# A change to a kernel

A Trainium2 kernel in Tile. Each change is traced through the code before it is run; then its result is given, and at the end why.

## The inputs

From the reference program:

~~~python
D_MODEL = 1024
BATCH = 1
SEQ = 1024
DEPTH = 2
CHUNK = 64
N_AB = (DEPTH + 1) // 2
N_C = DEPTH // 2
RMS_EPS = 1e-6
RG_WIDTH = D_MODEL
RG_BLOCKS = 16
RG_BLOCK = RG_WIDTH // RG_BLOCKS
RG_CONV = 4
RG_C = 8.0
HG_HEADS = 8
HG_DK = D_MODEL // HG_HEADS
HG_DV = D_MODEL // HG_HEADS
HG_KW = HG_HEADS * HG_DK
HG_VW = HG_HEADS * HG_DV
AB_SPLITS = (RG_WIDTH, RG_WIDTH, HG_KW, HG_KW, HG_VW, HG_VW)
AB_IN = sum(AB_SPLITS)
AB_OUT = RG_WIDTH + HG_VW
RW_HEAD = 64
RW_HEADS = D_MODEL // RW_HEAD
RW_WIDTH = RW_HEADS * RW_HEAD
RW_DECAY_LORA = 64
RW_AAA_LORA = 64
RW_GN_EPS = 64e-5
kernel_name = "hybrid_rglru_hgrn2_rwkv7_trunk"
_first_inputs = setup_inputs
_narrow_inputs = setup_inputs
~~~

The reference program's inputs, by name, type and shape:

~~~text
x: float32 [1, 1024, 1024]
pre_norm: float32 [2, 1024]
post_norm: float32 [2, 1024]
ab_w_in: float32 [1, 1024, 6144]
ab_w_out: float32 [1, 2048, 1024]
rg_conv_w: float32 [1, 4, 1024]
rg_conv_b: float32 [1, 1024]
rg_w_a: float32 [1, 16, 64, 64]
rg_b_a: float32 [1, 1024]
rg_w_x: float32 [1, 16, 64, 64]
rg_b_x: float32 [1, 1024]
rg_lambda: float32 [1, 1024]
hg_lower_bounds: float32 [3, 1024]
hg_out_norm: float32 [1, 128]
rw_mu: float32 [1, 6, 1024]
rw_w_in: float32 [1, 4, 1024, 1024]
rw_w_out: float32 [1, 1024, 1024]
rw_w0: float32 [1, 1024]
rw_w1: float32 [1, 1024, 64]
rw_w2: float32 [1, 64, 1024]
rw_a0: float32 [1, 1024]
rw_a1: float32 [1, 1024, 64]
rw_a2: float32 [1, 64, 1024]
rw_k_k: float32 [1, 1024]
rw_k_a: float32 [1, 1024]
rw_r_k: float32 [1, 16, 64]
rw_ln_w: float32 [1, 1024]
rw_ln_b: float32 [1, 1024]
~~~

## The kernel

This version passes the check below. Parts that the changes do not touch are left out, as marked.

~~~python
from contextlib import ExitStack
import concourse.bass as bass
import concourse.tile as tile
from concourse import mybir
from concourse.masks import make_identity
F32 = mybir.dt.float32
F32R = mybir.dt.float32r
U8 = mybir.dt.uint8
AF = mybir.ActivationFunctionType
ALU = mybir.AluOpType
AX = mybir.AxisListType
PSUM = bass.MemoryType.PSUM
DRAM = bass.MemoryType.DRAM
P = 128
S = 1024
D = 1024
KT = D // P
HALF = 512
EPS = 1e-6
GN_EPS = 64e-5
KAPPA = 0.6065306597126334
VECS = ["pre0", "pre1", "cw0", "cw1", "cw2", "cw3", "cb", "ba", "bx", "lam", "lb0", "lb1", "lb2",
        "mu0", "mu1", "mu2", "mu3", "mu4", "mu5", "w0", "a0", "kk", "ka", "rk"]
VIDX = {n: i * KT for i, n in enumerate(VECS)}
NV = len(VECS) * KT
class Steps:
    def __init__(self, gen, parts):
        self.gen, self.parts = gen, parts
    def __next__(self):
        return next(self.gen)
class Net:
    def __init__(self, tc, ctx, a, out):
        self.tc, self.nc, self.ctx, self.a, self.out = tc, tc.nc, ctx, a, out
        self.const = ctx.enter_context(tc.tile_pool(name="const", bufs=1))
        self.dram = ctx.enter_context(tc.tile_pool(name="dram", bufs=1, space=DRAM))
        self.psx = ExitStack()
        self.psd = self.psx.enter_context(self.pool("psd", 4, space=PSUM))
        self.pss = self.psx.enter_context(self.pool("pss", 4, space=PSUM))
        self.dps = lambda: self.psd.tile([P, HALF], F32, name="mm")
        self.consts()
        self.mgd = self.dram.tile([2 * KT, P, S], F32, name="mgd")
        self.x1d = self.dram.tile([S, D], F32, name="x1d")
# ... lines 43 to 59 left out
    def pool(self, name, bufs, **kw):
        return self.tc.tile_pool(name=name, bufs=bufs, reuse_waits="tile", **kw)
    def consts(self):
        nc, c = self.nc, self.const
        self.ident = c.tile([P, P], F32, name="ident")
        make_identity(nc, self.ident)
        self.vec = c.tile([P, NV], F32, name="vec")
        nc.sync.dma_start(out=self.vec, in_=self.a["vec"])
        self.mhalf = c.tile([P, 64], F32, name="mhalf")
        nc.vector.memset(self.mhalf, -0.5)
        self.gnorm = c.tile([P, 1], F32, name="gnorm")
        nc.sync.dma_start(out=self.gnorm, in_=self.a["gnorm"])
    def v(self, name, e):
        i = VIDX[name] + e
        return self.vec[:, i:i + 1]
    def mask_from(self, pool, tmp, name, shape, conds):
# ... lines 76 to 79 left out
        m = tmp.tile([P, n], F32, name="mask_f")
# ... lines 81 to 87 left out
        u = pool.tile([P, n], U8, name=name)
        nc.vector.tensor_copy(u, m)
        return u
    def weights(self, cx, name, units, bufs):
        self.wp = cx.enter_context(self.pool(name, bufs))
        self.order, self.ahead = list(units), None
    def load_unit(self):
        nc, i = self.nc, self.order.pop(0)
        parts = []
        for h in range(2):
            w = self.wp.tile([P, 1024], F32, name="w", bufs=2)
            nc.gpsimd.dma_start(out=w, in_=self.a["W"][i, :, h * 1024:(h + 1) * 1024])
            hi = self.wp.tile([P, 1024], F32R, name="wh")
            nc.scalar.copy(hi, w)
            lo = self.wp.tile([P, 1024], F32R, name="wl")
            nc.gpsimd.tensor_sub(lo, w, hi.bitcast(F32))
            parts.append((hi, lo))
        return parts
    def unit(self):
        w = self.ahead or self.load_unit()
        self.ahead = self.load_unit() if self.order else None
        return w
    def split(self, x, hi, lo, eng=None):
        self.nc.scalar.copy(hi, x)
        (eng or self.nc.vector).tensor_sub(lo, x, hi.bitcast(F32))
    def dense_t2(self, w, e, uh, ul, th):
        nc = self.nc
        ps = self.psd.tile([P, HALF], F32, name="mm")
# ... lines 116 to 125 left out
    def dense_t(self, *args):
        g = self.dense_t2(*args)
        try:
            while True:
                next(g)
        except StopIteration as e:
            return e.value
    def dense_n(self, w, uh, ul, tt):
        nc = self.nc
        ps = self.dps()[:, 0:256]
        sl = slice(tt % 4 * P, (tt % 4 + 1) * P)
        for k in range(KT):
            a, b = uh[tt // 4][k][:, sl], ul[tt // 4][k][:, sl]
            c = slice(k % 4 * 256, (k % 4 + 1) * 256)
            h, l = w[k // 4][0][:, c], w[k // 4][1][:, c]
            nc.tensor.matmul(ps, lhsT=a, rhs=h, start=(k == 0), stop=False)
            nc.tensor.matmul(ps, lhsT=a, rhs=l, start=False, stop=False)
            nc.tensor.matmul(ps, lhsT=b, rhs=h, start=False, stop=(k == KT - 1))
        return ps
    def rstd(self, pool, ss, n, scale, eps):
        nc = self.nc
        r = pool.tile([P, n], F32, name="rstd")
        nc.gpsimd.tensor_scalar(r, ss, scale, eps, ALU.mult, ALU.add)
        nc.gpsimd.tensor_tensor(r, r, self.mhalf[:, 0:n], ALU.pow)
        return r
    def rstd2(self, pool, ss, n, scale, eps):
        nc = self.nc
        v, r, t = (pool.tile([P, n], F32, name=f"{k}{n}") for k in ("rv", "rr", "rt"))
        nc.vector.tensor_scalar(v, ss, scale, eps, ALU.mult, ALU.add)
        nc.scalar.activation(r, v, AF.Sqrt)
        nc.vector.reciprocal(r, r)
        nc.vector.tensor_mul(t, r, r)
        nc.vector.scalar_tensor_tensor(t, t, -0.5, v, ALU.mult, ALU.mult)
        nc.vector.scalar_tensor_tensor(r, t, 1.5, r, ALU.add, ALU.mult)
        return r
    def norm_rows(self, pool, x, sq):
        nc = self.nc
        ss = pool.tile([P, 1], F32, name="ss")
        nc.scalar.activation(sq, x, AF.Square, accum_out=ss)
        return self.rstd(pool, ss, 1, 1.0 / D, EPS)
    def layer0(self):
        tc, nc, a = self.tc, self.nc, self.a
        with ExitStack() as cx:
# ... lines 169 to 171 left out
            u3 = lambda n: [up.tile([P, KT, HALF], F32R, name=n) for _ in range(2)]
            uh3, ul3 = u3("uh"), u3("ul")
            uh, ul = ([[t[:, k, :] for k in range(KT)] for t in u] for u in (uh3, ul3))
            with ExitStack() as c2:
                xp = c2.enter_context(self.pool("xp", 3))
                gain = xp.tile([P, D], F32, name="gain", bufs=1)
                for tt in range(8):
                    x = xp.tile([P, D], F32, name="x")
# ... lines 180 to 182 left out
                    sq = xp.tile([P, D], F32, name="sq", bufs=2)
# ... lines 184 to 186 left out
                    for kh in range(2):
                        ps = self.pss.tile([P, 4, P], F32, name="sm")
# ... lines 189 to 197 left out
    def hgrn(self, cx, uh, ul):
# ... lines 199 to 203 left out
        lb = c.tile([P, KT], F32, name="lb")
        olb = c.tile([P, KT], F32, name="olb")
        e = [c.tile([P, KT], F32, name=f"lbe{i}") for i in range(3)]
        l = [self.vec[:, VIDX[f"lb{i}"]:VIDX[f"lb{i}"] + KT] for i in range(3)]
        mx = c.tile([P, KT], F32, name="lbm")
# ... lines 209 to 220 left out
        for b in (1, 2, 4, 8, 16):
# ... lines 222 to 224 left out
            lev[b] = c.tile([P, 256], U8, name=f"m_l{b}")
# ... lines 226 to 228 left out
        def dense():
            for j in range(4):
                VG = []
                for name in ("V", "G"):
                    w = self.unit()
                    VG.append([big.tile([P, 4, 256], F32, name=name) for _ in range(2)])
                    for tt in range(8):
# ... lines 236 to 239 left out
                        else:
                            sg = hp.tile([P, 256], F32, name="sg")
# ... lines 242 to 247 left out
                for th in range(2):
                    tr = []
                    for hd in range(2):
                        hh = 2 * j + hd
                        pq = yield from self.dense_t2(wq, hd, uh, ul, th)
                        sg = hp.tile([P, HALF], F32, name="sgq")
                        nc.scalar.activation(sg, pq, AF.Sigmoid)
                        Q = hp.tile([P, HALF], F32, name="Q", bufs=4)
                        nc.vector.tensor_mul(Q, pq, sg)
                        pf = yield from self.dense_t2(wf, hd, uh, ul, th)
                        F = hp.tile([P, HALF], F32, name="F", bufs=4)
                        nc.scalar.activation(F, pf, AF.Sigmoid)
                        nc.vector.tensor_scalar(F, F, olb[:, hh:hh + 1], lb[:, hh:hh + 1], ALU.mult, ALU.add)
                        K = hp.tile([P, HALF], F32, name="K", bufs=4)
# ... lines 262 to 266 left out
        for _ in dense():
# ... lines 268 to 272 left out
    def advance(gens):
        try:
            next(gens[0])
        except StopIteration:
            gens.pop(0)
    def hgrn_half(self, hp, stp, th, tr, st, diag, lev):
        nc = self.nc
        ST, tot = [], []
        for Q, F, K, V, G, row in tr:
            S_ = hp.tile([P, 4, P], F32, name="ST", bufs=4)
            nc.gpsimd.memset(S_, 0.0)
            ps = self.pss.tile([P, 4, P], F32, name="sm")
# ... lines 285 to 292 left out
        for b in (1, 2, 4, 8, 16, 32, 64):
            n = 64 // b
            for i, (Q, F, K, V, G, row) in enumerate(tr):
                Qv = Q.rearrange("p (c n two b) -> p c n two b", c=4, two=2, b=b)
                ps = self.pss.tile([P, 4, 64], F32, name="sm")
# ... lines 298 to 317 left out
            for i, (Q, F, K, V, G, row) in enumerate(tr):
                N = 4 * n
# ... lines 320 to 326 left out
                nt = hp.tile([P, N], F32, name=f"tot{b}")
# ... lines 328 to 330 left out
        for i, (Q, F, K, V, G, row) in enumerate(tr):
            ps = self.pss.tile([P, 4, P], F32, name="sm")
            for c in range(4):
                nc.tensor.transpose(ps[:, c, :], K[:, c * P:(c + 1) * P], self.ident)
            KN = hp.tile([P, 4, P], F32, name="KN")
            nc.scalar.copy(KN, ps)
            pz = self.pss.tile([P, 4, P], F32, name="sm")
            for c in range(4):
                nc.tensor.matmul(pz[:, c, :], lhsT=KN[:, c, :], rhs=V[:, c, :], start=True, stop=True)
            po = self.pss.tile([P, 4, P], F32, name="sm")
            s = st[i]
            for c in range(4):
# ... lines 343 to 345 left out
                ns = stp.tile([P, P], F32, name=f"st{i}")
# ... lines 347 to 353 left out
            sq = hp.tile([P, 4, P], F32, name="sqo")
            nc.scalar.activation(sq, po, AF.Square)
            ms = hp.tile([P, 4], F32, name="ms")
            nc.vector.tensor_reduce(ms, sq, AX.X, ALU.add)
            r = self.rstd(hp, ms, 4, 1.0 / P, EPS)
            OG = sq
# ... lines 360 to 362 left out
            ps = self.pss.tile([P, 4, P], F32, name="sm")
            for c in range(4):
                nc.tensor.transpose(ps[:, c, :], OG[:, c, :], self.ident)
            M = hp.tile([P, HALF], F32, name="sgq")
            nc.scalar.mul(M, ps.rearrange("p c t -> p (c t)"), self.gnorm)
            nc.sync.dma_start(out=self.mgd[row, :, th * HALF:(th + 1) * HALF], in_=M)
    def rglru(self, cx, uh, ul):
# ... lines 370 to 372 left out
        t = [sp.tile([P, KT], F32, name=f"sp{i}") for i in range(4)]
# ... lines 374 to 386 left out
        cneg = c.tile([P, KT], F32, name="cneg")
        cpos = c.tile([P, KT], F32, name="cpos")
# ... lines 389 to 392 left out
        for nm in ("rg_w_a", "rg_w_x"):
            w = sp.tile([P, KT, P], F32, name="bd_" + nm)
# ... lines 395 to 400 left out
        for j in range(4):
# ... lines 402 to 404 left out
            for e2 in range(2):
                e = 2 * j + e2
                XP = rp.tile([P, 4 + S], F32, name="XP", bufs=2)
                nc.gpsimd.memset(XP[:, 0:4], 0.0)
                for th in range(2):
                    ps = self.dense_t(wx, e2, uh, ul, th)
                    nc.scalar.copy(XP[:, 4 + th * HALF:4 + (th + 1) * HALF], ps)
                    xc = rp.tile([P, HALF], F32, name="xc")
# ... lines 413 to 419 left out
                    for i, bn in ((0, "ba"), (1, "bx")):
                        ps = self.pss.tile([P, HALF], F32, name="sm")
                        nc.tensor.matmul(ps, lhsT=bd[i][:, e, :], rhs=xc, start=True, stop=True)
                        gt = rp.tile([P, HALF], F32, name=f"gate{i}")
# ... lines 424 to 427 left out
            for e2 in range(2):
                for th in range(2):
                    ps = self.dense_t(wg, e2, uh, ul, th)
                    sg = rp.tile([P, HALF], F32, name="sgr")
# ... lines 432 to 435 left out
            for e, th, xc, gr, gi in inst:
                T = rp.tile([P, HALF], F32, name="T")
                nc.scalar.activation(T, gr, AF.Tanh, scale=cpos[:, e:e + 1])
                nc.scalar.activation(gr, gr, AF.Exp, scale=cneg[:, e:e + 1])
                a2 = rp.tile([P, HALF], F32, name="a2")
# ... lines 441 to 445 left out
            for (e, th, xc, gr, gi), T, sg in zip(inst, Ws, gs):
                nc.scalar.activation(T, T, AF.Sqrt)
                nc.vector.tensor_mul(xc, xc, T)
                H = rp.tile([P, HALF], F32, name="H", bufs=2)
# ... lines 450 to 454 left out
    def out0(self, cx):
        tc, nc, a = self.tc, self.nc, self.a
        up = self.u1pool
        self.ut = [up.tile([P, 1 + S], F32, name="ut") for _ in range(KT)]
# ... lines 459 to 464 left out
        self.mt = rp
        post = rp.tile([P, D], F32, name="post", bufs=1)
        nc.sync.dma_start(out=post, in_=a["rows"][0:1, :].broadcast_to([P, D]))
        for th in range(2):
            mh, ml = {}, {}
            for kg in order:
                for k4 in range(4):
                    k = kg * 4 + k4
                    m = mp.tile([P, HALF], F32, name="m", bufs=2)
                    nc.sync.dma_start(out=m, in_=self.mgd[k, :, th * HALF:(th + 1) * HALF])
                    mh[k] = mp.tile([P, HALF], F32R, name="mh")
                    ml[k] = mp.tile([P, HALF], F32R, name="ml")
                    self.split(m, mh[k], ml[k])
            Y = [rp.tile([P, D], F32, name="Y", bufs=4) for _ in range(4)]
            for dh in range(2):
                ps = [self.psd.tile([P, HALF], F32, name="mm") for _ in range(4)]
# ... lines 481 to 494 left out
            for t4 in range(4):
                tt = th * 4 + t4
                y = Y[t4]
                x = rp.tile([P, D], F32, name="xr")
                nc.sync.dma_start(out=x, in_=a["x"][tt * P:(tt + 1) * P, :])
                sq = rp.tile([P, D], F32, name="sq1")
# ... lines 501 to 506 left out
            for k in range(KT):
                ps = self.pss.tile([P, HALF], F32, name="sm")
# ... lines 509 to 514 left out
    def mix(self, p, k, th, out):
        nc = self.nc
        o = 1 + th * HALF
        u, sh = self.ut[k][:, o:o + HALF], self.ut[k][:, o - 1:o - 1 + HALF]
        nc.scalar.mul(out, u, self.omu[:, p * KT + k:p * KT + k + 1])
        nc.vector.scalar_tensor_tensor(out, sh, self.v(f"mu{p}", k), out, ALU.mult, ALU.add)
    def mix_parts(self, mp, p, th, eng=None):
        parts = [], []
        def steps():
            for k in range(KT):
                for x, n in zip(parts, "hl"):
                    x.append(mp.tile([P, HALF], F32R, name=f"x{n}{th}"))
                m = self.mt.tile([P, HALF], F32, name="mix", bufs=2)
                self.mix(p, k, th, m)
                self.split(m, parts[0][k], parts[1][k], eng)
                yield
        return Steps(steps(), parts)
    def mixes(self, mp, p, th, eng=None):
        hi = [mp.tile([P, HALF], F32R, name=f"xh{th}") for _ in range(KT)]
        lo = [mp.tile([P, HALF], F32R, name=f"xl{th}") for _ in range(KT)]
        for k in range(KT):
            m = self.mt.tile([P, HALF], F32, name="mix", bufs=2)
            self.mix(p, k, th, m)
            self.split(m, hi[k], lo[k], eng)
        return hi, lo
    def layer1_consts(self):
        nc, c = self.nc, self.const
        self.egc = c.tile([P, 16, KT], F32, name="egc")
        self.bon = c.tile([P, 8, 2, KT], F32, name="bon")
        self.omu = c.tile([P, 6 * KT], F32, name="omu")
        mu0 = VIDX["mu0"]
        nc.vector.tensor_scalar(self.omu, self.vec[:, mu0:mu0 + 6 * KT], -1.0, 1.0, ALU.mult, ALU.add)
        cols = lambda n: self.vec[:, VIDX[n]:VIDX[n] + KT]
        self.hw0, self.ha0, self.hka, self.omka = (c.tile([P, KT], F32, name=n) for n in ("hw0", "ha0", "hka", "omka"))
        nc.vector.tensor_scalar(self.hw0, cols("w0"), 0.5, None, ALU.mult)
        nc.vector.tensor_scalar(self.ha0, cols("a0"), 0.5, None, ALU.mult)
        nc.vector.tensor_scalar(self.hka, cols("ka"), 0.5, None, ALU.mult)
        nc.vector.tensor_scalar(self.omka, cols("ka"), -0.5, 1.0, ALU.mult, ALU.add)
    def layer1_proj(self):
        tc, nc, a = self.tc, self.nc, self.a
        dt = lambda n, s: self.dram.tile(s, F32, name=n)
        self.rd = dt("rd", [KT, P, S])
        self.ard = dt("ard", [16, P, KT, P])
        self.bkd = dt("bkd", [16, P, KT, P])
        self.abd = dt("abd", [16, 32, 32, 32])
        self.a12d = dt("a12d", [16, 2, 32, KT, 32])
        self.xb = dt("xb", [8, 64, 16, 48])
        self.ytd = dt("ytd", [16, P, HALF])
        self.vd = dt("vd", [S, D])
        self.vbd = dt("vbd", [S, D])
        self.gd = dt("gd", [S, D])
        both = lambda x, y: ((x[0], y[0]), (x[1], y[1]))
        with ExitStack() as cx:
            self.weights(cx, "wp2", range(32, 48), 4)
            mp = cx.enter_context(self.pool("mx", KT))
            with ExitStack() as c2:
                lp = c2.enter_context(self.pool("lora", 1))
                l2 = lp.tile([P, D], F32, name="l2")
                nc.sync.dma_start(out=l2, in_=a["lora2"])
                LT = lp.tile([P, S], F32, name="LT")
                with ExitStack() as c3:
                    self.mt = c3.enter_context(self.pool("mt", 2))
                    l1 = self.mt.tile([P, KT, P], F32, name="l1", bufs=1)
                    nc.sync.dma_start(out=l1, in_=a["lora1"])
                    hi, lo = both(self.rmix, self.mixes(mp, 0, 1))
                    def receptance(w, j, th):
                        for e2 in range(2):
                            ps = self.dense_t(w, e2, hi, lo, th)
                            o = self.mt.tile([P, HALF], F32, name="r")
                            nc.scalar.copy(o, ps)
                            nc.sync.dma_start(out=self.rd[2 * j + e2, :, th * HALF:(th + 1) * HALF], in_=o)
# ... lines 586 to 590 left out
                    for th in range(2):
                        sl = slice(th * HALF, (th + 1) * HALF)
                        ps = [self.pss.tile([P, HALF], F32, name="sm") for _ in range(2)]
                        for k in range(KT):
                            for i in range(2):
                                r = slice(i * 64, (i + 1) * 64)
                                m = self.mt.tile([P, HALF], F32, name="mix")
# ... lines 598 to 609 left out
                with ExitStack() as c3:
                    kp = c3.enter_context(self.pool("kp", 2))
                    self.sel = kp.tile([P, 2], F32, name="sel", bufs=1)
                    nc.vector.memset(self.sel, 0.0)
                    nc.vector.memset(self.sel[0:64, 0:1], 1.0)
                    nc.vector.memset(self.sel[64:128, 1:2], 1.0)
                    rks = kp.tile([P, KT, 2], F32, name="rks", bufs=1)
# ... lines 617 to 620 left out
                    cst = kp.tile([P, 8, 64], F32, name="cst", bufs=1)
                    nc.gpsimd.memset(cst, 1.0)
                    nc.gpsimd.memset(cst[:, :, 0:1], 0.0)
                    self.rks, self.cst, self.LT, self.l2 = rks, cst, LT, l2
                    self.psd = c3.enter_context(self.pool("psd2", 3, space=PSUM))
                    self.pss = c3.enter_context(self.pool("pss2", 2, space=PSUM))
                    run = []
                    advance = lambda: [g for g in run if next(g, True) is None]
                    order = [(j, th) for j in range(2) for th in range(2)] + [(2, 0), (3, 0), (2, 1), (3, 1)]
                    w, self.mt = {}, kp
                    v0, v1 = (self.mix_parts(mp, 2, th, nc.gpsimd) for th in range(2))
                    for j, th in order:
                        if j not in w:
                            w[j] = self.unit()
                        for e2 in range(2):
                            e = 2 * j + e2
                            pk = self.dense_t(w[j], e2, hi, lo, th)
                            R = kp.tile([P, HALF], F32, name="R", bufs=3)
                            nc.sync.dma_start(out=R, in_=self.rd[e, :, th * HALF:(th + 1) * HALF])
                            run.append(self.prep(kp, e, th, pk, R))
                            run = advance()
                            if j > 1 and th == 1:
                                next(v0), next(v0)
                    vh, vl = both(v0.parts, v1.parts)
                    vw = self.unit()
                    for tt in range(4):
                        run = advance()
                        self.vpiece(vw, vh, vl, 0, tt)
                        next(v1), next(v1)
            self.chain_phase(cx, mp, vh, vl, vw)
    def vpiece(self, w, hi, lo, j, tt):
        nc = self.nc
        ps = self.dense_n(w, hi, lo, tt)
        rs, cs = slice(tt * P, (tt + 1) * P), slice(j * 256, (j + 1) * 256)
        o = self.mt.tile([P, 256], F32, name="vg", bufs=2)
        nc.scalar.copy(o, ps)
        nc.sync.dma_start(out=self.vd[rs, cs], in_=o)
        vb = self.mt.tile([P, 256], F32, name="vb", bufs=2)
        g4 = lambda x: x.rearrange("p (g v) -> p g v", v=64)
        b = self.bon[:, tt, j // 2, (j % 2) * 4:(j % 2) * 4 + 4]
        nc.gpsimd.tensor_mul(g4(vb), g4(o), b.rearrange("p (g o) -> p g o", o=1).broadcast_to([P, 4, 64]))
        nc.sync.dma_start(out=self.vbd[rs, cs], in_=vb)
    def gpiece(self, w, hi, lo, j, tt):
        nc = self.nc
        ps = self.dense_n(w, hi, lo, tt)
        rs, cs = slice(tt * P, (tt + 1) * P), slice(j * 256, (j + 1) * 256)
        o = self.mt.tile([P, 256], F32, name="vg", bufs=2)
        nc.scalar.activation(o, ps, AF.Sigmoid)
        nc.vector.tensor_mul(o, ps, o)
        nc.sync.dma_start(out=self.gd[rs, cs], in_=o)
    def chain_phase(self, cx, mp, hi, lo, w):
        nc, a = self.nc, self.a
        both = lambda x, y: ((x[0], y[0]), (x[1], y[1]))
        self.mp = mp
        self.psb = cx.enter_context(self.pool("psb", 1, space=PSUM))
        self.nd = 0
        def dps():
            self.nd += 1
            return self.bank("pd" if self.nd % 2 else "pe")
        self.dps = dps
        self.big = big = cx.enter_context(self.pool("cb", 1))
        self.cc = [cx.enter_context(self.pool("cc0", 1))]
        self.mt = cx.enter_context(self.pool("mt2", 2))
        ivx = ExitStack()
        self.iv = ivx.enter_context(self.pool("iv", 2))
        self.invert_consts()
        self.merges = []
        self.solves = [self.solve_pairs(i) for i in (0, 2, 4, 6)]
        self.SV, self.YTc, self.G, self.Y, self.yd = {}, {}, {}, {}, self.dram.tile([16, P, HALF], F32, name="yd")
        for j in range(4):
            w = self.unit() if j else w
            for tt in range(0 if j else 4, 8):
                self.vpiece(w, hi, lo, j, tt)
                self.background(4)
                if j == 3 and tt == 4:
                    g0 = self.mixes(mp, 3, 0, nc.gpsimd)
        g1 = self.mixes(mp, 3, 1, nc.gpsimd)
        self.u1ctx.close()
        self.cc.append(cx.enter_context(self.pool("cc1", 1, side="right")))
        hi, lo = both(g0, g1)
        self.chain_consts()
# ... lines 702 to 704 left out
        for _ in self.gram(0):
            pass
        self.dps = lambda: self.bank("po")
        def gates():
            for j in range(4):
                w = self.unit()
                for tt in range(8):
                    self.gpiece(w, hi, lo, j, tt)
                    yield
        def output():
            for tt in range(8):
                yield from self.project(tt)
        self.fill = gates()
        for ch in range(16):
            if ch == 8:
                while self.solves or self.merges:
                    self.background(8)
                ivx.close()
                self.gp = cx.enter_context(self.pool("gp", 2))
                self.output_consts()
                self.W = {}
# ... lines 726 to 734 left out
            for i, _ in enumerate(self.chain(ch)):
                self.background(6)
                next(gr, None)
                if ch > 0:
                    next(self.fill, None)
                if ch == 8 and i < 2:
                    self.norm(i)
                if ch == 8 or ch == 9 and i < 2:
                    self.output_weight(ch - 8, i) if ch == 8 else (self.output_weight(1, 2 * i), self.output_weight(1, 2 * i + 1))
            for _ in gr:
# ... lines 745 to 747 left out
        for _ in self.fill:
            pass
    def background(self, n):
        for _ in range(n):
            if not self.solves:
                break
            if next(self.solves[0], True) is not None:
                self.solves.pop(0)
        if self.merges and next(self.merges[0], True) is not None:
            self.merges.pop(0)
    def solve_pairs(self, i):
        for _ in zip(self.invert(i), self.invert(i + 1)):
            yield
        self.merges += [self.merge(ch) for ch in range(2 * i, 2 * i + 4)]
    def output_weight(self, dh, i):
        nc = self.nc
        w = self.wp.tile([P, 1024], F32, name="w", bufs=2)
        nc.gpsimd.dma_start(out=w, in_=self.a["W"][48 + i // 2 * 2 + dh, :, i % 2 * 1024:(i % 2 + 1) * 1024])
        for q in range(2):
            hi = self.mp.tile([P, HALF], F32R, name=f"xh{dh}")
            lo = self.mp.tile([P, HALF], F32R, name=f"xl{dh}")
            self.split(w[:, q * HALF:(q + 1) * HALF], hi, lo, nc.gpsimd)
            self.W[2 * i + q, dh] = hi, lo
    def prep(self, kp, e, th, pk, R):
        nc = self.nc
        LT, l2, rks, cst = self.LT, self.l2, self.rks, self.cst
        sl = slice(th * HALF, (th + 1) * HALF)
        cs = slice(th * 8, (th + 1) * 8)
        es = slice(e * P, (e + 1) * P)
        t = lambda n, **kw: kp.tile([P, HALF], F32, name=n, **kw)
        c3 = lambda x: x.rearrange("p (c t) -> p c t", t=64)
        pw = self.pss.tile([P, HALF], F32, name="l")
        nc.tensor.matmul(pw, lhsT=l2[0:64, es], rhs=LT[0:64, sl], start=True, stop=True)
        pa = self.pss.tile([P, HALF], F32, name="l")
        nc.tensor.matmul(pa, lhsT=l2[64:128, es], rhs=LT[64:128, sl], start=True, stop=True)
        KK, SQ = t("KK"), t("SQ")
        nc.scalar.activation(SQ, pk, AF.Square, scale=self.v("kk", e))
        SG, IC = t("SG"), t("IC", bufs=3)
# ... lines 786 to 788 left out
        pn = self.pss.tile([P, 4, 2], F32, name="n", bufs=1)
        for q in range(4):
            nc.tensor.matmul(pn[:, q, :], lhsT=SQ[:, q * P:(q + 1) * P], rhs=self.sel, start=True, stop=True)
        KP = t("KP")
        nc.scalar.activation(KP, IC, AF.Identity, scale=self.hka[:, e:e + 1], bias=self.omka[:, e:e + 1])
        GC = t("GC", bufs=3)
# ... lines 795 to 797 left out
        rn = kp.tile([P, 4, 2], F32, name="rn")
        nc.vector.tensor_scalar(rn, pn, 1e-24, None, ALU.max)
        nc.vector.reciprocal(rn, rn)
        E1 = kp.tile([P, 8, 65], F32, name="E1")
# ... lines 802 to 806 left out
        pr = self.pss.tile([P, HALF], F32, name="n", bufs=1)
# ... lines 808 to 812 left out
        BT = IC
        nc.vector.scalar_tensor_tensor(BT, IC, 0.5, E2, ALU.mult, ALU.mult)
        AR = kp.tile([P, 8, P], F32, name="AR", bufs=2)
        nc.vector.tensor_mul(AR[:, :, 64:128], c3(R), E1[:, :, 1:65])
        RK = R
# ... lines 818 to 824 left out
        ps = self.pss.tile([P, 8, 64], F32, name="s")
# ... lines 826 to 829 left out
        pb = self.pss.tile([P, 4, 2], F32, name="s")
# ... lines 831 to 833 left out
        AB = kp.tile([P, 8, 64], F32, name="AB")
# ... lines 835 to 847 left out
    def invert_consts(self):
        nc, iv = self.nc, self.iv
        self.YT = [iv.tile([P, KT, 64], F32, name=f"YT{i}", bufs=1) for i in range(2)]
        for t in self.YT:
            nc.gpsimd.memset(t, 0.0)
        self.YI = iv.tile([P, 8, 48], F32, name="YI", bufs=1)
        nc.gpsimd.memset(self.YI, 0.0)
        for d in range(2):
            for r in range(8):
                nc.gpsimd.memset(self.YI[64 * d:64 * d + 64, r, 8 * d + r:48:32], 1.0)
    def invert(self, cp):
        nc, iv = self.nc, self.iv
        BL = iv.tile([P, 1024], F32, name="BL")
        for d in range(2):
            nc.sync.dma_start(out=BL[64 * d:64 * d + 64],
                              in_=self.abd[2 * cp:2 * cp + 2].rearrange("c m s t -> (c m) (s t)"))
        nc.gpsimd.memset(BL[:, 0:1024:33], 1.0)
        YP = iv.tile([P, 8, 48], F32, name="YP")
        nc.gpsimd.tensor_copy(YP, self.YI)
        PR = iv.tile([P, 512], F32, name="PR")
        def fv(t, off, dims):
            return bass.AP(t.tensor, t.offset + off, [list(t.ap[0])] + dims)
        yield
        def solve(yo, nk, ao):
            for i in range(1, 16):
                n = i + 1
                kd = [[16, nk]] if nk > 1 else []
                k0 = [[0, nk]] if nk > 1 else []
                pr = fv(PR, 0, ([[8 * n, nk]] if nk > 1 else []) + [[n, 8], [1, n]])
                nc.vector.tensor_mul(pr, fv(YP, yo, kd + [[48, 8], [1, n]]),
                                     fv(BL, ao + i, k0 + [[0, 8], [32, n]]))
                yield
                nc.vector.tensor_reduce(fv(YP, yo + i, kd + [[48, 8]]), pr, AX.X, ALU.add)
                yield
        yield from solve(0, 1, 0)
        for q in range(4):
            pr = fv(PR, 0, [[256, 2], [16, 16], [1, 16]])
            nc.vector.tensor_mul(pr, fv(YP, q * 96, [[48, 2], [0, 16], [1, 16]]),
                                 fv(BL, 16, [[0, 2], [1, 16], [32, 16]]))
            yield
            nc.vector.tensor_reduce(YP[:, 2 * q:2 * q + 2, 16:32], pr, AX.X, ALU.add)
            yield
        yield from solve(16, 2, 528)
        for d in range(2):
            nc.sync.dma_start(out=self.xb[cp, :, 8 * d:8 * d + 8, :], in_=YP[64 * d:64 * d + 64])
        yield
    def merge(self, ch):
        nc, iv, cp = self.nc, self.iv, ch // 2
        YT = self.YT[ch % 2]
        for i in range(2):
# ... lines 898 to 903 left out
        A12 = iv.tile([P, KT, 32], F32, name="A12", bufs=1)
        for h in range(2):
            nc.sync.dma_start(out=A12[64 * h:64 * h + 32], in_=self.a12d[ch, h])
        yield
        X1 = iv.tile([P, KT, 32], F32, name="X1", bufs=1)
        F = iv.tile([P, KT, 32], F32, name="F", bufs=1)
        nc.vector.transpose(X1.rearrange("p e t -> p (e t)"), YT[:, :, 0:32])
        yield
        ps = self.bank("pi").rearrange("p (e t) -> p e t", t=64)
        for e in range(KT):
            for h in range(2):
                r, r2 = slice(64 * h, 64 * h + 32), slice(64 * h + 32, 64 * h + 64)
                nc.tensor.matmul(ps[r2, e, 0:32], lhsT=A12[r, e, :], rhs=X1[r, e, :], start=True, stop=True)
        for h in range(2):
            r2 = slice(64 * h + 32, 64 * h + 64)
            nc.scalar.copy(F[r2], ps[r2, :, 0:32])
        yield
        ps = self.bank("pi").rearrange("p (e t) -> p e t", t=64)
        for e in range(KT):
            for h in range(2):
                r, r2 = slice(64 * h, 64 * h + 32), slice(64 * h + 32, 64 * h + 64)
                nc.tensor.matmul(ps[r, e, 0:32], lhsT=F[r2, e, :], rhs=YT[r2, e, 32:64], start=True, stop=True)
        for h in range(2):
            r = slice(64 * h, 64 * h + 32)
            nc.scalar.copy(YT[r, :, 32:64], ps[r, :, 0:32])
        nc.sync.dma_start(out=self.ytd[ch], in_=YT.rearrange("p e t -> p (e t)"))
    def chain_consts(self):
        nc, big = self.nc, self.big
        gm = big.tile([P, P], F32, name="gm")
        for lo_, base in ((0, 0), (64, 64)):
            m = big.tile([P, P], F32, name="mask_g")
            mv = m.rearrange("p (a b) -> p a b", b=64)
            nc.gpsimd.memset(m, 1.0)
            nc.gpsimd.affine_select(out=mv, in_=mv, pattern=[[1, 2], [1, 64]], compare_op=ALU.is_ge, fill=0.0,
                                    base=base - 1, channel_multiplier=-1)
            nc.vector.tensor_copy(gm[lo_:lo_ + 64, :], m[lo_:lo_ + 64, :])
        self.gm = gm
    def output_consts(self):
        nc, a = self.nc, self.a
        rows = []
        for i in range(2):
            r = self.gp.tile([P, HALF], F32, name=f"ln{i}", bufs=1)
            for h in range(2):
                nc.sync.dma_start(out=r[64 * h:64 * h + 64], in_=a["ln"][i, h:h + 1, :].broadcast_to([64, HALF]))
            rows.append(r)
        self.lnw, self.lnb = rows
        self.post = self.gp.tile([P, D], F32, name="post1", bufs=1)
        nc.sync.dma_start(out=self.post, in_=a["rows"][1:2, :].broadcast_to([P, D]))
    BANKS = {"pg": ("g", 2), "pt": ("t", 1), "pq": ("t", 1), "pi": ("t", 1), "pc": ("c", 2), "py": ("y", 1),
             "po": ("o", 2), "pd": ("o", 2), "pe": ("g", 2)}
    def bank(self, name):
        tag, n = self.BANKS[name]
        return self.psb.tile([P, HALF], F32, name=name, tag=tag, bufs=n)
    def values(self, ch):
        nc = self.nc
        SV = self.SV[ch] = self.cc[ch % 2].tile([P, 2, KT, 64], F32, name="SV")
        for h in range(2):
            o = 64 - 64 * h
            nc.sync.dma_start(out=SV[o:o + 64, h].rearrange("p e v -> p (e v)"),
                              in_=self.vd[ch * 64:(ch + 1) * 64, h * HALF:(h + 1) * HALF])
        YT = self.YTc[ch] = self.cc[ch % 2].tile([P, KT, 64], F32, name="YTc")
        nc.sync.dma_start(out=YT.rearrange("p e t -> p (e t)"), in_=self.ytd[ch])
    def gram(self, ch):
        nc = self.nc
        GM = self.cc[ch % 2].tile([P, 2, KT, P], F32, name="GM")
        for h in range(2):
            hs = slice(64 * h, 64 * h + 64)
            nc.sync.dma_start(out=GM[hs, h], in_=self.ard[ch, hs])
        BK = self.big.tile([P, KT, P], F32, name="BK")
        nc.sync.dma_start(out=BK, in_=self.bkd[ch])
        RB = self.cc[ch % 2].tile([P, KT, 64], F32, name="RB")
        bc = lambda x, n: x.rearrange("p (o t) -> p o t", o=1).broadcast_to([n, 4, x.shape[-1]])
        yield
        for eg in range(2):
            ps = [self.bank("pg").rearrange("p (q t) -> p q t", t=P) for _ in range(2)]
            for q in range(4):
                for h in range(2):
                    hs = slice(64 * h, 64 * h + 64)
                    nc.tensor.matmul(ps[h][:, q, :], lhsT=BK[hs, eg * 4 + q, :], rhs=GM[hs, h, eg * 4 + q, :],
                                     start=True, stop=True)
            for h in range(2):
                es = slice(eg * 4, eg * 4 + 4)
                b, k = slice(64 * h, 64 * h + 64), slice(64 - 64 * h, 128 - 64 * h)
                nc.vector.tensor_mul(GM[k, h, es, :], ps[h][k], bc(self.gm[k, :], 64))
                nc.vector.tensor_mul(RB[b, es, :], ps[h][b, :, 64:128], bc(self.gm[b, 64:128], 64))
            yield
        BS = self.big.tile([P, KT, P], F32, name="BS")
        eg_ = self.egc[:, ch, :].rearrange("p (e o) -> p e o", o=1).broadcast_to([P, KT, P])
        nc.gpsimd.tensor_mul(BS, BK, eg_)
        NK = self.cc[ch % 2].tile([P, KT, P], F32, name="NK")
        for eg in range(2):
            ps = self.bank("pt").rearrange("p (q t) -> p q t", t=P)
            for q in range(4):
                nc.tensor.transpose(ps[:, q, :], BS[:, eg * 4 + q, :], self.ident)
            nc.scalar.copy(NK[:, eg * 4:eg * 4 + 4, :], ps)
        self.G[ch] = GM, RB, NK
    def chain(self, ch):
        nc = self.nc
        GM, RB, NK = self.G.pop(ch)
        SV, YT = self.SV.pop(ch), self.YTc.pop(ch)
        H = [slice(0, 64), slice(64, 128)]
        eh = [(e, h) for e in range(KT) for h in range(2)]
        pv = lambda ps: ps.rearrange("p (e v) -> p e v", v=64)
        ps = pv(self.bank("pc"))
        for e, h in eh:
            nc.tensor.matmul(ps[H[h], e, :], lhsT=GM[:, h, e, 0:64], rhs=SV[:, h, e, :], start=True, stop=True)
        B = self.cc[ch % 2].tile([P, KT, 64], F32, name="B")
        nc.scalar.copy(B, ps)
        py = pv(self.bank("py"))
# ... lines 1013 to 1015 left out
        if ch < 15:
            se = self.cc[ch % 2].tile([P, KT, 64], F32, name="se")
# ... lines 1018 to 1021 left out
        ps = pv(self.bank("pc"))
        for e, h in eh:
            nc.tensor.matmul(ps[H[h], e, :], lhsT=YT[H[h], e, :], rhs=B[H[h], e, :], start=True, stop=True)
        for h in range(2):
            (nc.scalar.copy if h else nc.vector.tensor_copy)(SV[H[h], h], ps[H[h]])
        yield
        if ch < 15:
            ps = pv(self.bank("pc"))
            for e, h in eh:
                nc.tensor.matmul(ps[H[h], e, :], lhsT=NK[:, e, H[h]], rhs=SV[:, h, e, :], start=True, stop=True)
            for h in range(2):
                nc.vector.tensor_add(self.SV[ch + 1][H[h], h], ps[H[h]], se[H[h]])
        yield
        for e, h in eh:
            nc.tensor.matmul(py[H[h], e, :], lhsT=RB[H[h], e, :], rhs=SV[H[h], h, e, :], start=False, stop=(e == KT - 1),
                             skip_group_check=True)
        y = self.cc[ch % 2].tile([P, HALF], F32, name="B")
        nc.scalar.copy(y, py.rearrange("p e v -> p (e v)"))
        nc.sync.dma_start(out=self.yd[ch], in_=y)
        yield
    def norm(self, ch):
        nc, gp = self.nc, self.gp
        g3 = lambda x: x.rearrange("p (g v) -> p g v", v=64)
        bc = lambda x: x.rearrange("p (g o) -> p g o", o=1).broadcast_to([P, KT, 64])
        y = gp.tile([P, HALF], F32, name="yn")
        nc.sync.dma_start(out=y, in_=self.yd[ch])
        V = gp.tile([P, HALF], F32, name="V1")
        G = gp.tile([P, HALF], F32, name="G1")
        for h in range(2):
            hs = slice(64 * h, 64 * h + 64)
            src = (slice(ch * 64, (ch + 1) * 64), slice(h * HALF, (h + 1) * HALF))
            nc.sync.dma_start(out=V[hs], in_=self.vbd[src])
            nc.sync.dma_start(out=G[hs], in_=self.gd[src])
        nc.gpsimd.tensor_add(V, V, self.lnb)
        nc.gpsimd.tensor_mul(V, V, G)
        nc.gpsimd.tensor_mul(G, G, self.lnw)
        m = gp.tile([P, KT], F32, name="m8")
        nc.vector.tensor_reduce(m, g3(y), AX.X, ALU.add)
        nc.vector.tensor_scalar(m, m, 1.0 / 64, None, ALU.mult)
        nc.vector.tensor_sub(g3(y), g3(y), bc(m))
        sq = gp.tile([P, HALF], F32, name="sq2", bufs=1)
        nc.scalar.activation(sq, y, AF.Square)
        va = gp.tile([P, KT], F32, name="va")
# ... lines 1065 to 1070 left out
    def turn(self, ch):
        nc, y, p = self.nc, self.Y.pop(ch), ch % 2
        if p == 0:
            self.yh = self.wp.tile([P, KT, P], F32R, name="yh", tag="wh")
            self.yl = self.wp.tile([P, KT, P], F32R, name="yl", tag="wl")
        ps = self.bank("pq")
        for q in range(4):
            nc.tensor.transpose(ps[:, q * P:(q + 1) * P], y[:, q * P:(q + 1) * P], self.ident)
        T = slice(64 * p, 64 * p + 64)
        self.split(ps.rearrange("p (k t) -> p k t", t=64), self.yh[:, :, T], self.yl[:, :, T])
    def project(self, tt):
        nc, gp = self.nc, self.gp
        sl = slice(tt * P, (tt + 1) * P)
        yh, yl = self.yh, self.yl
        ss = gp.tile([P, 2], F32, name="ss2")
        o = self.wp.tile([P, D], F32, name="o", tag="wh")
        x1 = self.wp.tile([P, D], F32, name="x1", tag="wl")
        nc.sync.dma_start(out=x1, in_=self.x1d[sl, :])
        for dh in range(2):
# ... lines 1090 to 1101 left out
            sq = gp.tile([P, HALF], F32, name="sq2", bufs=1)
# ... lines 1103 to 1105 left out
        s1 = gp.tile([P, 1], F32, name="s1")
# ... lines 1107 to 1116 left out
def pack(inputs):
# ... lines 1118 to 1122 left out
    vg = rw[2:].reshape(2, D, KT, 2, 64).transpose(0, 1, 3, 2, 4).reshape(2, D, D)
# ... lines 1124 to 1127 left out
    W = np.concatenate([w_in, w_out0, rw, w_out1], axis=0)
    src = {"pre0": f["pre_norm"][0], "pre1": f["pre_norm"][1], "cb": f["rg_conv_b"][0], "ba": f["rg_b_a"][0],
           "bx": f["rg_b_x"][0], "lam": f["rg_lambda"][0], "w0": f["rw_w0"][0], "a0": f["rw_a0"][0],
           "kk": f["rw_k_k"][0], "ka": f["rw_k_a"][0], "rk": f["rw_r_k"][0].reshape(-1)}
# ... lines 1132 to 1145 left out
def kernel(**inputs):
# ... lines 1147 to 1151 left out
    for name, arr in packed.items():
        arrays["in_" + name] = arr
        aps[name] = nc.dram_tensor("in_" + name, arr.shape, mybir.dt.from_np(arr.dtype), kind="ExternalInput").ap()
    out = nc.dram_tensor("out_0", (S, D), F32, kind="ExternalOutput").ap()
# ... lines 1156 to 1161 left out
~~~

## The check

Each version is built for the chip and then run in the instruction-level simulator with its race detector on. The run must end, and the outputs must be finite and agree with the reference within bounds. A version can fail by a data race, a semaphore race, a deadlock, NaN or inf, wrong values, a read of memory that it has not written, or a refusal by the build. The simulator fills memory that was never written with NaN and refuses most reads of bytes that still belong to an earlier tile. Tile gives a tile its slot at its first write; tiles of one tag take their slots in the order in which the code first writes them, while other ready work may be reordered; a deadlock over slots is found when the kernel is built.

## Change 1, to the kernel above

~~~diff
--- before.py
+++ after.py
@@ -560,8 +560,7 @@
         self.a12d = dt("a12d", [16, 2, 32, KT, 32])
         self.xb = dt("xb", [8, 64, 16, 48])
         self.ytd = dt("ytd", [16, P, HALF])
-        self.vd = dt("vd", [S, D])
-        self.vbd = dt("vbd", [S, D])
+        self.vd = dt("vd", [S, 2, D])
         self.gd = dt("gd", [S, D])
         both = lambda x, y: ((x[0], y[0]), (x[1], y[1]))
         with ExitStack() as cx:
@@ -627,7 +626,7 @@
                     run = []
                     advance = lambda: [g for g in run if next(g, True) is None]
                     order = [(j, th) for j in range(2) for th in range(2)] + [(2, 0), (3, 0), (2, 1), (3, 1)]
-                    w, self.mt = {}, kp
+                    w, self.mt, self.vgb = {}, kp, 2
                     v0, v1 = (self.mix_parts(mp, 2, th, nc.gpsimd) for th in range(2))
                     for j, th in order:
                         if j not in w:
@@ -652,19 +651,18 @@
         nc = self.nc
         ps = self.dense_n(w, hi, lo, tt)
         rs, cs = slice(tt * P, (tt + 1) * P), slice(j * 256, (j + 1) * 256)
-        o = self.mt.tile([P, 256], F32, name="vg", bufs=2)
+        vo = self.mt.tile([P, 2, 256], F32, name="vg", bufs=self.vgb)
+        o, vb = vo[:, 0], vo[:, 1]
         nc.scalar.copy(o, ps)
-        nc.sync.dma_start(out=self.vd[rs, cs], in_=o)
-        vb = self.mt.tile([P, 256], F32, name="vb", bufs=2)
-        g4 = lambda x: x.rearrange("p (g v) -> p g v", v=64)
-        b = self.bon[:, tt, j // 2, (j % 2) * 4:(j % 2) * 4 + 4]
-        nc.gpsimd.tensor_mul(g4(vb), g4(o), b.rearrange("p (g o) -> p g o", o=1).broadcast_to([P, 4, 64]))
-        nc.sync.dma_start(out=self.vbd[rs, cs], in_=vb)
+        for g in range(4):
+            gs = slice(g * 64, (g + 1) * 64)
+            nc.scalar.mul(vb[:, gs], ps[:, gs], self.bon[:, tt, j // 2, (j % 2) * 4 + g:(j % 2) * 4 + g + 1])
+        nc.sync.dma_start(out=self.vd[rs, :, cs], in_=vo)
     def gpiece(self, w, hi, lo, j, tt):
         nc = self.nc
         ps = self.dense_n(w, hi, lo, tt)
         rs, cs = slice(tt * P, (tt + 1) * P), slice(j * 256, (j + 1) * 256)
-        o = self.mt.tile([P, 256], F32, name="vg", bufs=2)
+        o = self.mt.tile([P, 2, 256], F32, name="vg", bufs=self.vgb)[:, 0]
         nc.scalar.activation(o, ps, AF.Sigmoid)
         nc.vector.tensor_mul(o, ps, o)
         nc.sync.dma_start(out=self.gd[rs, cs], in_=o)
@@ -680,7 +678,7 @@
         self.dps = dps
         self.big = big = cx.enter_context(self.pool("cb", 1))
         self.cc = [cx.enter_context(self.pool("cc0", 1))]
-        self.mt = cx.enter_context(self.pool("mt2", 2))
+        self.mt, self.vgb = cx.enter_context(self.pool("mt2", 2)), 3
         ivx = ExitStack()
         self.iv = ivx.enter_context(self.pool("iv", 2))
         self.invert_consts()
@@ -691,7 +689,7 @@
             w = self.unit() if j else w
             for tt in range(0 if j else 4, 8):
                 self.vpiece(w, hi, lo, j, tt)
-                self.background(4)
+                self.background(5)
                 if j == 3 and tt == 4:
                     g0 = self.mixes(mp, 3, 0, nc.gpsimd)
         g1 = self.mixes(mp, 3, 1, nc.gpsimd)
@@ -753,8 +751,9 @@
                 break
             if next(self.solves[0], True) is not None:
                 self.solves.pop(0)
-        if self.merges and next(self.merges[0], True) is not None:
-            self.merges.pop(0)
+        for g in self.merges[:2]:
+            if next(g, True) is not None:
+                self.merges.remove(g)
     def solve_pairs(self, i):
         for _ in zip(self.invert(i), self.invert(i + 1)):
             yield
@@ -901,12 +900,13 @@
                 o = 64 * h + 32 * i
                 nc.sync.dma_start(out=YT[o:o + 16, :, 32 * i:32 * i + 32], in_=xv[:, :, 0:32])
                 nc.sync.dma_start(out=YT[o + 16:o + 32, :, 32 * i + 16:32 * i + 32], in_=xv[:, :, 32:48])
-        A12 = iv.tile([P, KT, 32], F32, name="A12", bufs=1)
+        A12 = iv.tile([P, KT, 32], F32, name="A12", bufs=2)
         for h in range(2):
             nc.sync.dma_start(out=A12[64 * h:64 * h + 32], in_=self.a12d[ch, h])
-        yield
-        X1 = iv.tile([P, KT, 32], F32, name="X1", bufs=1)
-        F = iv.tile([P, KT, 32], F32, name="F", bufs=1)
+        for _ in range(3):
+            yield
+        X1 = iv.tile([P, KT, 32], F32, name="X1", bufs=2)
+        F = A12
         nc.vector.transpose(X1.rearrange("p e t -> p (e t)"), YT[:, :, 0:32])
         yield
         ps = self.bank("pi").rearrange("p (e t) -> p e t", t=64)
@@ -960,7 +960,7 @@
         for h in range(2):
             o = 64 - 64 * h
             nc.sync.dma_start(out=SV[o:o + 64, h].rearrange("p e v -> p (e v)"),
-                              in_=self.vd[ch * 64:(ch + 1) * 64, h * HALF:(h + 1) * HALF])
+                              in_=self.vd[ch * 64:(ch + 1) * 64, 0, h * HALF:(h + 1) * HALF])
         YT = self.YTc[ch] = self.cc[ch % 2].tile([P, KT, 64], F32, name="YTc")
         nc.sync.dma_start(out=YT.rearrange("p e t -> p (e t)"), in_=self.ytd[ch])
     def gram(self, ch):
@@ -1050,7 +1050,7 @@
         for h in range(2):
             hs = slice(64 * h, 64 * h + 64)
             src = (slice(ch * 64, (ch + 1) * 64), slice(h * HALF, (h + 1) * HALF))
-            nc.sync.dma_start(out=V[hs], in_=self.vbd[src])
+            nc.sync.dma_start(out=V[hs], in_=self.vd[src[0], 1, src[1]])
             nc.sync.dma_start(out=G[hs], in_=self.gd[src])
         nc.gpsimd.tensor_add(V, V, self.lnb)
         nc.gpsimd.tensor_mul(V, V, G)
~~~

### Trace

1. The hunks in order.
   - `vd` becomes `[S, 2, D]` and `vbd` is dropped. These are DRAM tiles.
   - `self.vgb = 2` is set beside `self.mt = kp`.
   - `vpiece` uses one tile `vo` `[P, 2, 256]`, tag `vg`. Four `nc.scalar.mul` calls from PSUM replace the GpSimd multiply, and one DMA replaces two.
   - `gpiece` takes half 0 of a tile of the same shape.
   - `mt2` gets `vgb = 3`.
   - `background(4)` becomes `background(5)` in the value loop.
   - `background` advances two merges instead of one.
   - `merge` has `A12` and `X1` at bufs=2, three yields after the loads, and `F = A12`.
   - `values` reads `vd[..., 0, ...]` and `norm` reads `vd[..., 1, ...]`.

2. `vpiece` shapes. `dense_n` returns `self.dps()[:, 0:256]`. `vo[:, 0]` and `vo[:, 1]` are `[128, 256]`. For g = 0, 1 and 3, `gs` is 0:64, 64:128 and 192:256. The scalar operand is `bon[:, tt, j // 2, (j % 2) * 4 + g : +1]`, a `[128, 1]` column. For j=3, g=3 the last index is 7 out of KT=8. The old broadcast gave column `(j%2)*4+g` to the same 64 values, so the product is the same. Can ScalarE take this form? It reads PSUM, writes fp32 SBUF, and a per-partition scale pointer is what `nc.scalar.mul(M, ps..., self.gnorm)` already passes. GpSimd never touches `ps`.

3. Writers of `vo`. The copy fills half 0 (1024 B) and the four muls fill half 1 (4 × 256 B). `nc.sync.dma_start(out=self.vd[rs, :, cs], in_=vo)` reads all 2048 B after both are written. The DRAM side is `[128, 2, 256]` with a contiguous last dim and partitions in dim 0 of the SBUF side. All bytes have a writer. The copy and the muls write disjoint bytes of `vo` and only share reads of `ps` on one engine, so nothing new is needed between them.

4. Does `bon` exist before the first read? The first `vpiece` call is at j=0, tt=0, after the `run = advance()` at the same place. The old GpSimd multiply read the same four columns in the same call. The write of `bon` in `prep` is left out. No read moved ahead of a generator step, and the change of reading engine gets its semaphore from the tile dependency.

5. Readers of `vd`. `values` takes `[64 rows, 0, 512]` into `[64, 512]`. `norm` builds `src` as two slices and takes `self.vd[src[0], 1, src[1]]`, also `[64, 512]`. For ch=15, rows 960:1024 are in range. Half 1 holds V·bonus as `vbd` did. No printed line still names `vbd`.

6. `gpiece`. The tile's half 0 is written by Sigmoid, then by `tensor_mul`, and only half 0 goes to `gd`. Half 1 is never written there, but nothing reads it. Tag `vg` in `mt2` has the same shape and bufs=3 for both callers; in `kp` only `vpiece` uses it, with 2. Consistent.

7. `merge` bytes with `F = A12`. DMAs write `A12[64h : 64h+32]`. The first matmuls read `lhsT=A12[r]` with r = 0:32 and 64:96. `nc.scalar.copy(F[r2], ps[r2, :, 0:32])` writes 32:64 and 96:128. The second matmuls read `F[r2]`. Is any A12 row overwritten while needed? No: r and r2 are disjoint, and the shape `[P, 8, 32]` equals the old F. Every F row read is written first. The start partitions of lhsT and rhs still match (r2 with `YT[r2]`).

8. Two merges at once. `solve_pairs` appends four merges: for i=0, ch 0..3. `for g in self.merges[:2]` iterates a copy, so `remove` is safe. Calls per merge from the printed lines: 3 yields, one after the transpose, one after the F copy, then the end, so 6 calls. Merges 0 and 1 start in the same `background` call and end in the same call. Then 2 and 3 become the front pair. Lists grow by four, so the front pair is always (even, odd).
   Can two live merges share `YT[ch % 2]`? Only with equal parity, and the pair is never so. Merge 2's DMAs into `YT[0]` are written after `nc.sync.dma_start(out=self.ytd[ch], in_=YT...)` of merge 0, and the tile dependency orders them. Part of the YT load is left out, but the target is unchanged.

9. Slots in lockstep. A12: merge 0 takes slot 0, merge 1 slot 1, merge 2 waits for merge 0's last matmul, which comes earlier in program order. X1 is alike. With the old bufs=1, A12 of merge 1 would wait on a later use by merge 0; with 2 it does not. PSUM tag `t` has one bank: each `pi` tile is obtained, filled and copied out between two yields, so merge 1's `pi` comes after merge 0's is read. `pt` and `pq` are used up within one stretch as well. No cycle.

10. Is `ytd[ch]` written in program order before `values(ch)`? Those calls are partly left out, so compare pace. `invert` yields 1 + 30 + 8 + 30 + 1 = 70 times, so a solve pair takes 71 advances. Value loop: 28 calls × 5 = 140 (was 112). Pair 0 is done at call 15; merges 0,1 end at call 20 and 2,3 at call 26, inside the loop. In the chain, at 6 per call: pair 1 needs 142, so chain call 1, merges 4,5 end at call 6. Formerly pair 1 ended at call 5 and merge 4 at call 8. Pair 2 (213): call 13, merges 8,9 at call 18, formerly from 17 to 20. Pair 3 (284): call 24, merges 12,13 at call 29, formerly merge 12 at 32. Each `ytd` write moves earlier than before, so no consumer can fall ahead.

11. SBUF in the chain phase, before `u1ctx.close()`, bytes per partition from printed lines:
    - wp2: 2·4096 + 4·4096 + 4·4096 = 40960.
    - mx: 4 tags × 8 × 2048 = 65536.
    - const: 512+768+256+32+512+512+192+128 = 2912.
    - ut: 8 × 4128 (4100 rounded up to 32) = 33024.
    - cb: 4096+4096+512+512 = 9216.
    - cc0: 8192+2048+4096+4096+2048+2048+2048 = 24576.
    - mt2: mix 4096 + vg 3·2048 = 10240 (was 8192).
    - iv: 4096+1536+8192+3072+4096+2048+2048 = 25088 (was 24064).

    The sum is 211552. The Trainium skill's SBUF page gives about 208 KiB usable on trn2, that is 212992, so 1440 bytes remain. The growth is 3072. An unseen tile in const or the u1 pool could consume the margin; the printed lines do not show one. After the close, `cc1` (24576) replaces 33024, and later `gp` replaces `iv`, so the peak is here. In `kp`, `vg` 2·2048 equals the old `vg` + `vb`, no growth.

12. Neighbours of the removed multiply. It carried a GpSimd wait on the ScalarE copy and the vb DMA wait. The new DMA waits on ScalarE alone, which wrote both halves. The PSUM bank is now held for five ScalarE reads, all before the next `bank("pd")` of that slot gets reused. The tile dependency covers its release.

13. Weighing. No certain fault emerges. Values, shapes, writers and generator order all close. The riskiest new access is F in A12's rows beside two merges in flight, closed by the disjoint slices r and r2 together with bufs=2 and the parity of `YT[ch % 2]`. The remaining hazard is space: the printed total fits by 1440 bytes, and unseen tiles could make the build refuse. The forecast is a pass, with refusal for space as the second possibility.

Verdict before the run: it passes the check (chance of passing: 78 in 100).

### Result

The version passed the check.

## Why change 1 passed

A near version produced NaN or inf:

~~~text
NonfiniteError: ytd_8339 has 65536 nan elements, 100%
~~~

From that version to this one (the hunks that bear on the fault; 6 others are left out):

~~~diff
--- before.py
+++ after.py
@@ -692,5 +690,5 @@
             for tt in range(0 if j else 4, 8):
                 self.vpiece(w, hi, lo, j, tt)
-                self.background(4)
+                self.background(5)
                 if j == 3 and tt == 4:
                     g0 = self.mixes(mp, 3, 0, nc.gpsimd)
@@ -906,8 +904,8 @@
         for h in range(2):
             nc.sync.dma_start(out=A12[64 * h:64 * h + 32], in_=self.a12d[ch, h])
-        for _ in range(5):
+        for _ in range(3):
             yield
         X1 = iv.tile([P, KT, 32], F32, name="X1", bufs=2)
-        F = iv.tile([P, KT, 32], F32, name="F", bufs=2)
+        F = A12
         nc.vector.transpose(X1.rearrange("p e t -> p (e t)"), YT[:, :, 0:32])
         yield
~~~

The weak spot is pace. `merge(ch)` writes `ytd[ch]` from a generator advanced by `background`, and `values(ch)` must be issued afterwards. Tile orders accesses as the code issues them, so a read issued before its write gets no wait for it.

The near version already advanced two merges per call, but had `for _ in range(5)` and `background(4)`. By the printed yields, a solve pair takes 71 advances and such a merge 8 calls. Pair 0 ended at value call 18, merges 0 and 1 at call 25, merges 2 and 3 at chain call 5. In the kernel before the change, merge 2 ended at chain call 1.

The message reports 65536 NaN, 100%. That is 128 × 512, one whole chunk of `ytd`, so it was read before any write. The chunk is not named; likely it is `ytd[2]`, since the `values` calls are left out.

Here `range(3)` makes a merge 6 calls and `background(5)` ends pair 0 at call 15. Merges 0 and 1 end at call 20, merges 2 and 3 at call 26 of 28, before the chain. These two lines restore the order. How much each contributes alone was not run. The order rule comes from the code and Tile's tracking; the message shows the unwritten chunk.

On a chip. No chip run of this version is shown, and a pass in the simulator leaves that open.

The trace in hindsight. Step 10 decided it, by comparing write times with the passing kernel. Its old times are partly false, because they ignore the queue of single merges. "merge 4 at call 8" should be 9, behind merge 3, which ends at 5. For merge 8, "formerly from 17 to 20" should be 22 to 25. "formerly merge 12 at 32" should be 41 by the same count, before the flush at `ch == 8` cuts it short. One new time is off for the same reason: "merges 12,13 at call 29" should be 30, because merges 10 and 11 hold the front pair through call 24. The conclusion that writes move earlier survives. Step 13 ranked the `F = A12` rows as riskiest; the near run points to merge pace instead. Step 10 lacked the left-out `values` calls, and step 4 the left-out `bon` write. The pass settles that the build found room, which step 11 left at 1440 bytes.

To carry over. When a change alters yields per generator or advances per call, count when each DRAM write is issued, queueing included, against the read of the same chunk; tracked dependencies cannot repair a read issued first.
